# A change to a kernel

A Trainium2 kernel in Tile for eight cores. Each change is traced through the code before it is run; then its result is given, and at the end why.

## The inputs

From the reference program:

~~~python
D_MODEL = 1024
BATCH = 1
SEQ = 1024
DEPTH = 1
N_META = 16
GRID_W = 64
EXPAND = 2
D_MIX = EXPAND * D_MODEL
GLA_WIDTH = D_MIX // 2
GLA_HEADS = 4
GLA_DV = GLA_WIDTH // GLA_HEADS
GLA_DK = GLA_DV // 2
GLA_KEY_WIDTH = GLA_HEADS * GLA_DK
GLA_GATE_RANK = 16
GLA_TAU = 16.0
GLA_CHUNK = 64
NA_WIDTH = D_MIX - GLA_WIDTH
NA_HEAD_DIM = 64
NA_HEADS = NA_WIDTH // NA_HEAD_DIM
NA_WIN_H_MAX = 8
NA_WIN_W = 16
RMS_EPS = 1e-6
IN_SPLIT_WIDTHS = (GLA_KEY_WIDTH, GLA_KEY_WIDTH, GLA_WIDTH, GLA_GATE_RANK, GLA_GATE_RANK, GLA_WIDTH,
                   NA_WIDTH, NA_WIDTH, NA_WIDTH, NA_WIDTH)
D_IN_PROJ = sum(IN_SPLIT_WIDTHS)
kernel_name = "hybrid_gla_natten_meta_encoder"
_drawn_inputs = setup_float32
def setup_float32(seed: int = 0) -> dict:
    key = jax.random.key(0)
    ks = jax.random.split(key, 16)
    f32 = jnp.float32
    nrm = lambda k, s, sc: jax.random.normal(k, s, f32) * sc
    return {
        "x": nrm(ks[0], (BATCH, SEQ, D_MODEL), 1.0),
        "meta_tokens": nrm(ks[1], (N_META, D_MODEL), 1.0),
        "norm_g": 1.0 + nrm(ks[2], (DEPTH, D_MODEL), 0.02),
        "w_in": nrm(ks[3], (DEPTH, D_MODEL, D_IN_PROJ), D_MODEL ** -0.5),
        "w_decay_fwd": nrm(ks[4], (DEPTH, GLA_GATE_RANK, GLA_KEY_WIDTH), GLA_GATE_RANK ** -0.5),
        "b_decay_fwd": nrm(ks[5], (DEPTH, GLA_KEY_WIDTH), 0.1),
        "w_decay_bwd": nrm(ks[6], (DEPTH, GLA_GATE_RANK, GLA_KEY_WIDTH), GLA_GATE_RANK ** -0.5),
        "b_decay_bwd": nrm(ks[7], (DEPTH, GLA_KEY_WIDTH), 0.1),
        "gla_out_norm_g": 1.0 + nrm(ks[8], (DEPTH, GLA_DV), 0.02),
        "q_norm_g": 1.0 + nrm(ks[9], (DEPTH, NA_HEAD_DIM), 0.02),
        "k_norm_g": 1.0 + nrm(ks[10], (DEPTH, NA_HEAD_DIM), 0.02),
        "rpb": nrm(ks[11], (DEPTH, NA_HEADS, 2 * NA_WIN_H_MAX - 1, 2 * NA_WIN_W - 1), 0.02),
        "meta_bias": nrm(ks[12], (DEPTH, NA_HEADS, N_META), 0.02),
        "w_out": nrm(ks[13], (DEPTH, D_MIX, D_MODEL), D_MIX ** -0.5),
    }
def setup_float32(seed=0):
    import zlib
    import numpy as np
    out = dict(_drawn_inputs(seed))
    spreads = {}
    factors = {'norm_g': 3.417,
     'b_decay_fwd': 4.758,
     'b_decay_bwd': 4.898,
     'gla_out_norm_g': 7.612,
     'q_norm_g': 8.0,
     'k_norm_g': 8.0,
     'rpb': 8.0,
     'meta_bias': 8.0}
    for name, (base, spread) in spreads.items():
        noise = np.random.default_rng([zlib.crc32(name.encode()), seed]).standard_normal(out[name].shape)
        drawn = base * np.exp(spread * noise) if base else spread * noise
        out[name] = __import__('jax').numpy.asarray(drawn.astype(out[name].dtype))
    for name, factor in factors.items():
        out[name] = (out[name] * factor).astype(out[name].dtype)
    return out
def setup_inputs():
    return {k: jnp.asarray(v).astype(jnp.bfloat16) for k, v in setup_float32(0).items()}
~~~

## The kernel

This version passes the check below.

~~~python
from contextlib import ExitStack
import ml_dtypes
import numpy as np
import concourse.bass as bass
import concourse.tile as tile
from concourse import mybir
from concourse.libnrt import PhysicalAddress, get_dma_mask_from_physical, logical_to_physical_core_id
from concourse.masks import make_identity
BF = mybir.dt.bfloat16
F32 = mybir.dt.float32
U16 = mybir.dt.uint16
ACT = mybir.ActivationFunctionType
OP = mybir.AluOpType
AX = mybir.AxisListType
NEG = -1.0e30
GROUP = [list(range(8))]
C8 = ("core_a", "core_b", "hbm")
C4 = ("core_a", "core_b")
def input_shard_spec():
    return {
        "w_decay_fwd": (None, None, C4),
        "b_decay_fwd": (None, C4),
        "w_decay_bwd": (None, None, C4),
        "b_decay_bwd": (None, C4),
        "gla_out_norm_g": (None, "hbm"),
        "rpb": (None, C8, None, None),
        "meta_bias": (None, C8, None),
    }
def _na_masks():
    out = np.zeros((2, 3, 128, 440), np.float32)
    for cb in range(2):
        for v, (q0, k0, nr) in enumerate(((0, 0, 8), (4, 0, 11), (12, 8, 8))):
            for qr in range(4):
                r = q0 + qr
                rs = min(max(r - 4, 0), 8)
                for qc in range(32):
                    c = cb * 32 + qc
                    cs = min(max(c - 8, 0), 48)
                    m = np.full((nr, 40), NEG, np.float32)
                    for i in range(nr):
                        if rs <= k0 + i < rs + 8:
                            lo = cs - cb * 24
                            m[i, lo:lo + 16] = 0.0
                    out[cb, v, qr * 32 + 31 - qc, :nr * 40] = m.reshape(-1)
    return out
def _consts():
    blk = np.zeros((128, 128), np.float32)
    blk[:64, :64] = 1.0 / 64
    blk[64:, 64:] = 1.0 / 64
    mf = np.zeros((128, 128), np.float32)
    mb = np.zeros((128, 128), np.float32)
    for j in range(128):
        for i in range(128):
            if i // 64 == j // 64:
                mf[j, i] = float(i >= j)
                mb[j, i] = float(i <= j)
    flip = np.zeros((128, 128), np.float32)
    for q in range(128):
        flip[q // 32 * 32 + 31 - q % 32, q] = 1.0
    rep = np.zeros((128, 128), np.float32)
    for p in range(128):
        rep[p % 32, p] = 1.0
    early = np.concatenate([blk, mf, mb, mf, mb, flip, rep], axis=1)
    return early, _na_masks().transpose(2, 0, 1, 3).reshape(128, -1)
def _rev(ap):
    (p, (st, n)) = ap.ap
    return bass.AP(ap.tensor, ap.offset + (n - 1) * st, [list(p), [-st, n]])
def kernel(tc, ins, outs):
    nc = tc.nc
    V, S, G, T = nc.vector, nc.scalar, nc.gpsimd, nc.tensor
    pid = nc.sync.partition_id()
    x, win, wout = ins["x"][0], ins["w_in"][0], ins["w_out"][0]
    c_early, c_masks = _consts()
    d_early = nc.inline_tensor(c_early.astype(ml_dtypes.bfloat16), name="cearly")
    d_masks = nc.inline_tensor(c_masks.astype(ml_dtypes.bfloat16), name="cmasks")
    d_pad = nc.dram_tensor("rpbpad", [30, 96], BF)
    d_v3 = nc.dram_tensor("v3", [2, 16, 40, 128], BF)
    with tc.sbuf_pool(name="c", bufs=1) as cp, tc.sbuf_pool(name="x", bufs=1) as xp, tc.sbuf_pool(name="r", bufs=2) as rp, ExitStack() as banks:
        S.preload_act_table_set("natural_log_exp_and_others")
        pp = banks.enter_context(tc.psum_pool(name="ps1", bufs=2, reuse_waits="tile"))
        def bank(tag, bufs):
            return lambda: pp.tile([128, 512], F32, name=tag, tag=tag, bufs=bufs)
        mm, yt, tpb = bank("mm", 3), bank("y", 3), bank("tp", 2)
        def tpt():
            return tpb()[:].bitcast(BF)
        warm = cp.tile([128, 128], BF, name="warm")
        V.memset(warm[:], 0.0)
        wps = yt()
        for i in range(36):
            T.matmul(wps[:, 0:128], warm[:], warm[:], start=True, stop=True)
        ident = cp.tile([128, 128], BF, name="ident")
        make_identity(nc, ident[:])
        ones = cp.tile([128, 128], BF, name="ones")
        G.memset(ones[:], 1.0)
        mhalf = cp.tile([128, 4], F32, name="mhalf")
        G.memset(mhalf[:], -0.5)
        eps = cp.tile([128, 1], F32, name="eps")
        G.memset(eps[:], 1e-6)
        one = cp.tile([128, 1], F32, name="one")
        G.memset(one[:], 1.0)
        xm = cp.tile([16, 1024], BF, name="xm")
        xt = [xp.tile([128, 1024], BF, name=f"x{t}", offset=2048 * t) for t in range(8)]
        ngB = cp.tile([128, 1024], BF, name="ngB")
        uT = [cp.tile([128, 8, 512], BF, name=f"uT{c}") for c in range(2)]
        uTm = cp.tile([128, 8, 16], BF, name="uTm")
        cearly = cp.tile([128, 7 * 128], BF, name="cearly_s")
        def load_x(t):
            nc.sync.dma_start(out=xt[t][:], in_=x[t * 128:(t + 1) * 128, :])
        W = {}
        def load_w(name, off, n):
            w = cp.tile([128, 8, n], BF, name="w_" + name)
            nc.sync.dma_start(out=w[:], in_=win[:, bass.ds(off, n) if not isinstance(off, int) else slice(off, off + n)].rearrange("(k p) n -> p k n", p=128))
            W[name] = w
        hd = (pid // 2) * 128
        wv = cp.tile([128, 8, 256], BF, name="w_v")
        W["v"] = wv
        def load_v(i, off):
            nc.sync.dma_start(out=wv[:, :, i * 128:(i + 1) * 128], in_=win[:, bass.ds(pid * 128 + off, 128)].rearrange("(k p) n -> p k n", p=128))
        load_x(0)
        nc.sync.dma_start(out=ngB[:], in_=ins["norm_g"][0].unsqueeze(0).to_broadcast([128, 1024]))
        load_x(1)
        load_v(0, 1024)
        load_x(2)
        load_v(1, 5152)
        load_x(3)
        load_w("r", 2048, 32)
        load_w("gk", hd + 512, 128)
        load_x(4)
        load_x(5)
        load_w("gq", hd + 0, 128)
        load_x(6)
        load_x(7)
        wd2 = cp.tile([32, 256], BF, name="wd2")
        G.memset(wd2[:], 0.0)
        nc.sync.dma_start(out=wd2[0:16, 0:128], in_=ins["w_decay_fwd"][0])
        nc.sync.dma_start(out=wd2[16:32, 128:256], in_=ins["w_decay_bwd"][0])
        col = cp.tile([128, 6], BF, name="col")
        nc.sync.dma_start(out=col[:, 2:3], in_=ins["b_decay_fwd"][0].unsqueeze(1))
        nc.sync.dma_start(out=col[:, 3:4], in_=ins["b_decay_bwd"][0].unsqueeze(1))
        nc.sync.dma_start(out=cearly[:], in_=d_early[:, :])
        nc.sync.dma_start(out=xm[:], in_=ins["meta_tokens"][:, :])
        load_w("nk", pid * 128 + 4128, 128)
        load_w("nq", pid * 128 + 3104, 128)
        for i, (nm) in enumerate(("q_norm_g", "k_norm_g")):
            for hh in range(2):
                nc.sync.dma_start(out=col[64 * hh:64 * hh + 64, i:i + 1], in_=ins[nm][0].unsqueeze(1))
        nc.sync.dma_start(out=col[:, 4:5], in_=ins["gla_out_norm_g"][0].unsqueeze(1))
        colf = cp.tile([128, 8], F32, name="colf")
        V.tensor_scalar(colf[:, 2:4], col[:, 2:4], -1.0, None, OP.mult)
        V.tensor_copy(colf[:, 4:5], col[:, 4:5])
        V.tensor_copy(colf[:, 1:2], col[:, 1:2])
        V.tensor_scalar(colf[:, 0:1], col[:, 0:1], 0.125, None, OP.mult)
        wd = cp.tile([128, 2, 128], BF, name="wd")
        rpb_s = cp.tile([30, 96], BF, name="rpb_s")
        G.memset(rpb_s[:], 0.0)
        nc.sync.dma_start(out=rpb_s[:, 32:63], in_=ins["rpb"][0].rearrange("h d j -> (h d) j"))
        nc.sync.dma_start(out=d_pad[:, :], in_=rpb_s[:])
        masks = xp.tile([128, 2, 3, 440], BF, name="masks", offset=0)
        nc.sync.dma_start(out=masks[:].rearrange("p a b c -> p (a b c)"), in_=d_masks[:, :])
        Ub = [[cp.tile([128, 12, 40], BF, name=f"U{h}{cb}") for cb in range(2)] for h in range(2)]
        for h in range(2):
            for cb in range(2):
                for qr in range(4):
                    src = bass.AP(d_pad[:, :].tensor, h * 1440 + (3 - qr) * 96 + 16 - 8 * cb, [[1, 32], [96, 12], [1, 40]])
                    nc.sync.dma_start(out=Ub[h][cb][32 * qr:32 * qr + 32, :, :], in_=src)
        mbt = cp.tile([128, 2, 16], BF, name="mbt")
        nc.sync.dma_start(out=mbt[:].rearrange("p h m -> p (h m)"), in_=ins["meta_bias"][0].rearrange("h m -> (h m)").unsqueeze(0).to_broadcast([128, 32]))
        load_w("ng", pid * 128 + 6176, 128)
        load_w("gg", pid * 128 + 2080, 128)
        wo = cp.tile([128, 16, 1024], BF, name="wo")
        xres = cp.tile([128, 1024], BF, name="xres")
        m01 = cp.tile([128, 512], BF, name="m01")
        G.memset(m01[:], 1.0)
        G.memset(m01[:].rearrange("p (c i) -> p c i", i=64)[:, :, 0:1], 0.0)
        blk = cearly[:, 0:128]
        gmask = cearly[:, 128:640]
        def norm_x(xin, P, outT, alt):
            ss = rp.tile([128, 1], F32, name="ss", bufs=4)
            junk = rp.tile([128, 1024], BF, name="junk", bufs=1)
            S.activation(junk[:P], xin[:], ACT.Square, scale=1.0 / 32, accum_out=ss[:P])
            rs = rp.tile([128, 1], F32, name="rs", bufs=4)
            S.activation(ss[:P], ss[:P], ACT.Ln, bias=eps[:P])
            S.activation(rs[:P], ss[:P], ACT.Exp, scale=-0.5)
            xs = rp.tile([128, 1024], BF, name="xs", bufs=2)
            if alt:
                xg = rp.tile([128, 1024], BF, name="xg", bufs=2)
                G.tensor_tensor(xg[:P], xin[:], ngB[:P], OP.mult)
                V.tensor_scalar(xs[:P], xg[:P], rs[:P], None, OP.mult)
            else:
                V.scalar_tensor_tensor(xs[:P], xin[:], rs[:P], ngB[:P], OP.mult, OP.mult)
            tp = tpt()
            for k in range(8):
                T.transpose(tp[:, k * 128:k * 128 + P], xs[:P, k * 128:(k + 1) * 128], ident[:P, :P])
            V.tensor_copy(outT, tp[:].rearrange("p (k n) -> p k n", k=8)[:, :, 0:P])
        def fm(name, c):
            ps = mm()
            n = 16 if c == 2 else 512
            u = uTm if c == 2 else uT[c]
            for k in range(8):
                T.matmul(ps[:, :n], W[name][:, k, :], u[:, k, :], start=k == 0, stop=k == 7)
            return ps, n
        knT = [cp.tile([128, n], BF, name=f"kn{i}") for i, n in enumerate((512, 512, 16))]
        qnT = [cp.tile([128, 512], BF, name=f"qn{i}") for i in range(2)]
        def qk_norm(pre, name, c, gcol, out):
            ps, n = pre
            sq = rp.tile([128, 512], BF, name="sq")
            S.activation(sq[:, :n], ps[:, :n], ACT.Square)
            ss = yt()
            T.matmul(ss[:, :n], blk, sq[:, :n], start=True, stop=True)
            l = rp.tile([128, 512], F32, name="gs")
            S.activation(l[:, :n], ss[:, :n], ACT.Ln, bias=eps[:])
            rr = rp.tile([128, 512], F32, name="rr")
            S.activation(rr[:, :n], l[:, :n], ACT.Exp, scale=-0.5)
            if name == "nq":
                for b in range(2):
                    pv = lambda a: a[:, 256 * b:256 * (b + 1)].rearrange("p (r cb c) -> p r cb c", r=4, cb=2)
                    for cb in range(2):
                        V.scalar_tensor_tensor(out[:, 256 * b + 128 * cb:256 * b + 128 * (cb + 1)].rearrange("p (r c) -> p r c", r=4), pv(ps)[:, :, cb, :], gcol, pv(rr)[:, :, cb, :], OP.mult, OP.mult)
            else:
                V.scalar_tensor_tensor(out[:], ps[:, :n], gcol, rr[:, :n], OP.mult, OP.mult)
        gqT = [cp.tile([128, 512], BF, name=f"gq{i}") for i in range(2)]
        gkT = [cp.tile([128, n], BF, name=f"gk{i}") for i, n in enumerate((512, 512, 16))]
        qin = [[cp.tile([128, 512], BF, name=f"qin{d}{i}") for i in range(2)] for d in range(2)]
        kin = [[cp.tile([128, n], BF, name=f"kin{d}{i}") for i, n in enumerate((512, 512, 16))] for d in range(2)]
        kst = [[cp.tile([128, n], BF, name=f"kst{d}{i}") for i, n in enumerate((512, 512, 16))] for d in range(2)]
        adec = [[cp.tile([128, n], F32, name=f"a{d}{i}") for i, n in enumerate((8, 8, 1))] for d in range(2)]
        def decay(c):
            n = 16 if c == 2 else 512
            u = uTm if c == 2 else uT[c]
            ps = mm()
            for k in range(8):
                j = k % 4
                T.matmul(ps[32 * j:32 * j + 32, :n], W["r"][:, k, :], u[:, k, :], start=k < 4, stop=k >= 4, tile_position=(0, 32 * j))
            rT = rp.tile([128, 512], BF, name="rT")
            S.activation(rT[:, :n], ps[:, :n], ACT.Copy)
            for d in range(1 if c == 2 else 2):
                y = yt()
                T.matmul(y[:, :n], wd[:, d, :], rT[:, :n], start=True, stop=True)
                yc = rp.tile([128, 512], F32, name="yc")
                V.tensor_scalar(yc[:, :n], y[:, :n], colf[:, 2 + d:3 + d], 40.0, OP.add, OP.min)
                S.activation(yc[:, :n], yc[:, :n], ACT.Exp)
                S.activation(yc[:, :n], yc[:, :n], ACT.Ln, bias=one[:])
                V.scalar_tensor_tensor(yc[:, :n], y[:, :n], colf[:, 2 + d:3 + d], yc[:, :n], OP.add, OP.max)
                gs = rp.tile([128, 512], F32, name="gs")
                if d == 0:
                    V.tensor_tensor_scan(gs[:, :n], m01[:, :n], yc[:, :n], 0.0, OP.mult, OP.add)
                    last = gs[:, 15:16] if c == 2 else gs[:].rearrange("p (c i) -> p c i", i=64)[:, :, 63]
                else:
                    V.tensor_tensor_scan(_rev(gs[:, :n]), m01[:, :n], _rev(yc[:, :n]), 0.0, OP.mult, OP.add)
                    last = gs[:].rearrange("p (c i) -> p c i", i=64)[:, :, 0]
                S.activation(adec[d][c][:], last, ACT.Exp, scale=-1.0 / 16)
                ei = rp.tile([128, 512], BF, name="ei")
                S.activation(ei[:, :n], gs[:, :n], ACT.Exp, scale=1.0 / 16)
                V.tensor_tensor(kin[d][c][:], gkT[c][:], ei[:, :n], OP.mult)
                if c == 2:
                    V.tensor_scalar(kst[d][c][:], kin[d][c][:], adec[d][c][:], None, OP.mult)
                else:
                    G.tensor_tensor(kst[d][c][:].rearrange("p (c i) -> p c i", i=64), kin[d][c][:].rearrange("p (c i) -> p c i", i=64), adec[d][c][:].unsqueeze(2).to_broadcast([128, 8, 64]), OP.mult)
                if c < 2:
                    e = rp.tile([128, 512], BF, name="e")
                    S.activation(e[:], gs[:], ACT.Exp, scale=-1.0 / 16)
                    V.tensor_tensor(qin[d][c][:], gqT[c][:], e[:], OP.mult)
        def gproj(c):
            ps, n = fm("gk", c)
            S.activation(gkT[c][:], ps[:, :n], ACT.Copy)
            if c < 2:
                ps, n = fm("gq", c)
                S.activation(gqT[c][:], ps[:, :n], ACT.Copy, scale=128 ** -0.5)
        vall = cp.tile([128, 8, 256], BF, name="vall")
        vm = cp.tile([16, 256], BF, name="vm")
        def vproj(t2):
            ps = mm()
            for i in range(2):
                t = 2 * t2 + i
                for k in range(8):
                    T.matmul(ps[:, i * 256:(i + 1) * 256], uT[t // 4][:, k, (t % 4) * 128:(t % 4 + 1) * 128], wv[:, k, :], start=k == 0, stop=k == 7)
            S.activation(vall[:, 2 * t2:2 * t2 + 2, :].rearrange("p a n -> p (a n)"), ps[:], ACT.Copy, scale=0.5)
        E = mybir.EngineType
        with tc.manual_schedule(engines={E.Activation, E.DVE}):
            for t in range(8):
                norm_x(xt[t], 128, uT[t // 4][:, :, (t % 4) * 128:(t % 4 + 1) * 128], t % 2)
                if t < 4:
                    for i in range(8):
                        T.matmul(wps[:, 0:128], xt[t][:, 0:128], xt[t][:, 128:256], start=True, stop=True)
                if t in (3, 5):
                    vproj((t - 3) // 2)
        wps = mm()
        T.matmul(wps[:, 0:256], cearly[0:32, 768:896], wd2[:], start=True, stop=True)
        V.tensor_scalar(wd[:].rearrange("p d n -> p (d n)"), wps[:, 0:256], -1.0, None, OP.mult)
        gproj(0)
        decay(0)
        gproj(1)
        decay(1)
        norm_x(xm, 16, uTm[:, :, :], 0)
        gproj(2)
        decay(2)
        ps = mm()
        for i in range(2):
            for k in range(8):
                T.matmul(ps[:, i * 16:(i + 1) * 16], wv[:, k, i * 128:(i + 1) * 128], uTm[:, k, :], start=k == 0, stop=k == 7)
        vmT = rp.tile([128, 32], BF, name="vmT", bufs=1)
        V.tensor_copy(vmT[:], ps[:, 0:32])
        tp = tpt()
        for i in range(2):
            T.transpose(tp[:16, i * 128:(i + 1) * 128], vmT[:, i * 16:(i + 1) * 16], ident[:])
        V.tensor_scalar(vm[:], tp[:16, 0:256], 0.5, None, OP.mult)
        vproj(2)
        vproj(3)
        V2 = cp.tile([128, 2, 12, 128], BF, name="V2")
        G.memset(V2[0:32, :, 8:12, :], 0.0)
        for cb in range(2):
            for par in range(2):
                nc.sync.dma_start(
                    out=d_v3[cb].rearrange("(t q) c f -> q c t f", q=2)[par],
                    in_=vall[64 * par + 24 * cb:64 * par + 24 * cb + 40, :, 128:256])
        v3f = [d_v3[cb].rearrange("r c f -> (r c) f") for cb in range(2)]
        for cb in range(2):
            for s0, r0, cnt in ((0, 0, 3), (3, 4, 3), (6, 8, 2)):
                nc.sync.dma_start(out=V2[0:120, cb, s0:s0 + cnt, :], in_=v3f[cb][r0 * 40:(r0 + 3 * cnt) * 40, :].rearrange("(g p) f -> p g f", p=120))
            for s0, r0 in ((8, 6), (9, 9), (10, 13), (11, 14)):
                nc.sync.dma_start(out=V2[24:104, cb, s0, :], in_=v3f[cb][r0 * 40:(r0 + 2) * 40, :])
            for s0 in range(8, 12):
                nc.sync.dma_start(out=V2[104:120, cb, s0, :], in_=vm[:, 128:256])
        SLOTS = ((0, 1, 8), (0, 1, 2, 9), (3, 4, 5, 10), (6, 7, 11))
        for i in range(4):
            nc.sync.dma_start(out=wo[:, 4 * i:4 * i + 4, :], in_=wout[512 * i:512 * (i + 1), :].rearrange("(k p) n -> p k n", p=128))
        nc.sync.dma_start(out=xres[:], in_=x[bass.ds(pid * 128, 128), :])
        banks.close()
        pp = banks.enter_context(tc.psum_pool(name="ps2", bufs=2, reuse_waits="tile"))
        mm, yt, att, acct, tpb = bank("mm", 3), bank("ss", 1), bank("at", 1), bank("u", 2), bank("tp", 1)
        AT = [cp.tile([128, 2, 2, 128], BF, name=f"AT{i}") for i in range(4)]
        for a in AT:
            G.memset(a[:], 0.0)
        kTok = [cp.tile([128, 4, 2, 128], BF, name=f"kTok{c}") for c in range(2)]
        kTm = cp.tile([16, 128], BF, name="kTm")
        tp = tpt()
        T.transpose(tp[:16, 0:128], kst[0][2][:], ident[:])
        V.tensor_copy(kTm[:], tp[:16, 0:128])
        for c in range(2):
            tp = tpt()
            for t in range(4):
                for d in range(2):
                    T.transpose(tp[:, (t * 2 + d) * 128:(t * 2 + d + 1) * 128], kst[d][c][:, t * 128:(t + 1) * 128], ident[:])
            S.copy(kTok[c][:].rearrange("p t d n -> p (t d n)"), tp[:])
        for t2 in range(4):
            ps = att()
            for i in range(2):
                t = t2 * 2 + i
                sl = slice((t % 4) * 128, (t % 4 + 1) * 128)
                for d in range(2):
                    T.matmul(ps[:, (i * 2 + d) * 128:(i * 2 + d + 1) * 128], kin[d][t // 4][:, sl], qin[d][t // 4][:, sl], start=True, stop=True)
            V.copy_predicated(AT[t2][:].rearrange("p t d n -> p (t d n)"), gmask.bitcast(U16), ps[:])
        St = [[cp.tile([128, 128], BF, name=f"S{d}_{c}") for c in range(16)] for d in range(2)]
        um = att()
        T.matmul(um[:, 0:128], kTm[:], vm[:, 0:128], start=True, stop=True)
        V.tensor_copy(St[0][0][:], um[:, 0:128])
        for q in range(4):
            us = [acct(), acct()]
            for p in range(2):
                for d in range(2):
                    for i in range(2):
                        t = (3 - q if d else q) * 2 + i
                        T.matmul(us[p][:, (d * 2 + i) * 128:(d * 2 + i + 1) * 128], kTok[t // 4][64 * p:64 * p + 64, t % 4, d, :], vall[64 * p:64 * p + 64, t, 0:128], start=True, stop=True)
            for j in range(4):
                for d in range(2):
                    i = 3 - j if d else j
                    c = (3 - q if d else q) * 4 + i
                    if c == (0 if d else 15):
                        continue
                    uu = us[i % 2][:, (d * 2 + i // 2) * 128:(d * 2 + i // 2 + 1) * 128]
                    if d and c == 15:
                        V.tensor_copy(St[1][14][:], uu)
                    else:
                        V.scalar_tensor_tensor(St[d][c - 1 if d else c + 1][:], St[d][c][:], adec[d][c // 8][:, c % 8:c % 8 + 1], uu, OP.mult, OP.add)
        qk = [("nk", 0), ("nq", 0), ("nk", 1), ("nq", 1), ("nk", 2)]
        pre = fm(*qk[0])
        for i, (nm, c) in enumerate(qk):
            cur = pre
            pre = fm(*qk[i + 1]) if i < 4 else None
            qk_norm(cur, nm, c, colf[:, 1:2] if nm == "nk" else colf[:, 0:1], knT[c] if nm == "nk" else qnT[c])
        def silu(ps, out):
            th = rp.tile([128, 512], BF, name="ei")
            S.activation(th[:], ps, ACT.Tanh, scale=0.5)
            V.scalar_tensor_tensor(out, th[:], 1.0, ps, OP.add, OP.mult)
        gates = {(nm, c): cp.tile([128, 512], BF, name=f"s{nm}{c}") for nm in ("gg", "ng") for c in range(2)}
        for nm in ("gg", "ng"):
            for c in range(2):
                ps, _ = fm(nm, c)
                silu(ps[:], gates[nm, c][:])
        B = {}
        for v, (nr, k0) in enumerate(((8, 4), (11, 0), (8, 0))):
            for cb in range(2):
                for h in range(2):
                    b = cp.tile([128, nr * 40 + 16], BF, name=f"B{v}{cb}{h}")
                    G.tensor_tensor(b[:, :nr * 40], Ub[h][cb][:, k0:k0 + nr, :].rearrange("p r c -> p (r c)"), masks[:, cb, v, :nr * 40], OP.add)
                    G.tensor_copy(b[:, nr * 40:], mbt[:, h, :])
                    B[v, cb, h] = b
        banks.close()
        pp = banks.enter_context(tc.psum_pool(name="ps3", bufs=2, reuse_waits="tile"))
        spt, mm, acct, tpb = bank("sp", 3), bank("g", 2), bank("ob", 1), bank("tp", 2)
        sendg = cp.tile([128, 8, 130], BF, name="sendg")
        gotg = cp.tile([128, 8, 130], BF, name="gotg")
        sendn = cp.tile([128, 8, 128], BF, name="sendn")
        gotn = cp.tile([128, 8, 128], BF, name="gotn")
        def gla_out(c):
            gs = gates["gg", c]
            o = mm()
            for i in range(4):
                t = c * 4 + i
                for d in range(2):
                    T.matmul(o[:, i * 128:(i + 1) * 128], vall[:, t, 0:128], AT[t // 2][:, t % 2, d, :], start=d == 0, stop=False, skip_group_check=True)
                for p in range(2):
                    ch = 2 * t + p
                    sl = slice((i * 2 + p) * 64, (i * 2 + p + 1) * 64)
                    T.matmul(o[:, sl], St[0][ch][:], qin[0][c][:, sl], start=False, stop=ch == 15, skip_group_check=True)
                    if ch < 15:
                        T.matmul(o[:, sl], St[1][ch][:], qin[1][c][:, sl], start=False, stop=True, skip_group_check=True)
            sq = rp.tile([128, 512], BF, name="sq")
            S.activation(sq[:], o[:], ACT.Square)
            V.scalar_tensor_tensor(sendg[:, 4 * c:4 * c + 4, 0:128], o[:].rearrange("p (t n) -> p t n", t=4), colf[:, 4:5], gs[:].rearrange("p (t n) -> p t n", t=4), OP.mult, OP.mult)
            ssp = mm()
            for i in range(4):
                T.matmul(ssp[:, i:i + 1], sq[:, i * 128:(i + 1) * 128], ones[:, 0:1], start=True, stop=True)
            V.tensor_copy(sendg[:, 4 * c:4 * c + 4, 128], ssp[:, 0:4])
            V.tensor_tensor(sendg[:, 4 * c:4 * c + 4, 129], ssp[:, 0:4], sendg[:, 4 * c:4 * c + 4, 128], OP.subtract)
        def kap(h, r0, nr, cb):
            out = []
            r = r0
            while r < r0 + nr:
                c = r // 8
                n = min(r0 + nr, 8 * c + 8) - r
                out.append((r - r0, n, knT[c][64 * h:64 * h + 64, :].rearrange("p (r w) -> p r w", w=64)[:, r - 8 * c:r - 8 * c + n, 24 * cb:24 * cb + 40]))
                r += n
            return out
        BLK = ((0, 8, 0), (0, 11, 1), (4, 11, 1), (8, 8, 2))
        blk_state = {}
        item_P = {}
        def na_scores(b, x4):
            cb, h = x4 // 2, x4 % 2
            k0, nr, v = BLK[b]
            n = nr * 40
            if x4 == 0:
                blk_state[b] = (rp.tile([128, 4], F32, name="sm", bufs=2), acct())
            q = qnT[b // 2][64 * h:64 * h + 64, (b % 2 * 2 + cb) * 128:(b % 2 * 2 + cb + 1) * 128]
            sp = spt()
            T.matmul(sp[:, :n + 16], cearly[:, 640:768], B[v, cb, h][:], start=True, stop=False, skip_group_check=True)
            for off, cnt, ka in kap(h, k0, nr, cb):
                T.matmul(sp[:, off * 40:(off + cnt) * 40], q, ka, start=False, stop=False, skip_group_check=True)
            T.matmul(sp[:, n:n + 16], q, knT[2][64 * h:64 * h + 64, :], start=False, stop=True, skip_group_check=True)
            nm = rp.tile([128, 1], F32, name="nm", bufs=4)
            V.tensor_reduce(nm[:], sp[:, :n + 16], AX.X, OP.max, negate=True)
            P = rp.tile([128, 456], BF, name="P", bufs=4)
            S.activation(P[:, :n + 16], sp[:, :n + 16], ACT.Exp, bias=nm[:], accum_out=blk_state[b][0][:, x4:x4 + 1])
            item_P[b, x4] = P
        def na_values(b, x4):
            cb, h = x4 // 2, x4 % 2
            n = BLK[b][1] * 40
            slots = SLOTS[b]
            g = len(slots)
            P = item_P[b, x4]
            sm, ob = blk_state[b]
            tp = tpt()
            for i in range(g):
                c0 = 120 * i if i < g - 1 else n + 16 - 120
                T.transpose(tp[:120, i * 128:(i + 1) * 128], P[:, c0:c0 + 120], ident[:])
            PT = rp.tile([128, 4, 128], BF, name="PT", bufs=4)
            (S.copy if x4 % 2 else V.tensor_copy)(PT[:120, :g, :].rearrange("p g n -> p (g n)"), tp[:120, :g * 128])
            for i, sl in enumerate(slots):
                T.matmul(ob[:, x4 * 64:(x4 + 1) * 64], PT[:120, i, :], V2[:120, cb, sl, h * 64:(h + 1) * 64], start=i == 0, stop=i == g - 1)
            if x4 < 3:
                return
            tpo = ob[:, 256:384].bitcast(BF)
            rc = rp.tile([128, 4], F32, name="rc", bufs=2)
            V.reciprocal(rc[:], sm[:])
            og = rp.tile([128, 256], BF, name="og")
            V.tensor_tensor(og[:].rearrange("p (h n) -> p h n", h=4), ob[:, 0:256].rearrange("p (h n) -> p h n", h=4), rc[:].unsqueeze(2).to_broadcast([128, 4, 64]), OP.mult)
            for cb in range(2):
                T.transpose(tpo[:, cb * 128:(cb + 1) * 128], og[:, cb * 128:(cb + 1) * 128], ident[:])
            dst = sendn[:, 2 * b:2 * b + 2, :].rearrange("p a n -> p (a n)").rearrange("p (r cb c) -> p cb r c", r=4, cb=2)
            gv = gates["ng", b // 2][:, (b % 2) * 256:(b % 2) * 256 + 256].rearrange("p (r cb c) -> p cb r c", r=4, cb=2)
            V.tensor_tensor(dst, tpo[:, 0:256].rearrange("p (cb r c) -> p cb r c", cb=2, r=4), gv, OP.mult)
        gla_out(0)
        gla_out(1)
        with tc.collective(replica_groups=GROUP, shared_outs=[gotg[:]], sems=1) as cc:
            inc = cc.remote_dma_broadcast_einops(gotg[:], sendg[:], remote_sem=cc.sems[0], rearrange="R p S f -> S p R f")
            cc.wait_inc(cc.sems[0], inc, acquire=[gotg[:]])
        items = [(b, x4) for b in range(4) for x4 in range(4)]
        na_scores(*items[0])
        na_scores(*items[1])
        for i in range(16):
            if i + 2 < 16:
                na_scores(*items[i + 2])
            na_values(*items[i])
        sh = rp.tile([128, 4], F32, name="sh", bufs=1)
        V.tensor_reduce(sh[:], gotg[:].rearrange("p (h e) n -> p h e n", e=2)[:, :, :, 128:130], AX.XY, OP.add)
        V.tensor_scalar(sh[:], sh[:], 4.0 / 256, 1e-6, OP.mult, OP.add)
        rh = rp.tile([128, 4], F32, name="rh", bufs=1)
        G.tensor_tensor(rh[:], sh[:], mhalf[:], OP.pow)
        dg = rp.tile([128, 4, 128], BF, name="e")
        for h in range(4):
            V.tensor_scalar(dg[:, h, :], ident[:], rh[:, h:h + 1], None, OP.mult)
        R = mm()
        T.matmul(R[:], ones[:], dg[:].rearrange("p h n -> p (h n)"), start=True, stop=True)
        gn = rp.tile([128, 4, 2, 128], BF, name="xs", bufs=2)
        V.tensor_tensor(gn[:], gotg[:].rearrange("p (h e) n -> p h e n", e=2)[:, :, :, 0:128], R[:].rearrange("p (h n) -> p h n", h=4).unsqueeze(2).to_broadcast([128, 4, 2, 128]), OP.mult)
        with tc.collective(replica_groups=GROUP, shared_outs=[gotn[:]], sems=1) as cc:
            inc = cc.remote_dma_broadcast_einops(gotn[:], sendn[:], remote_sem=cc.sems[0], rearrange="R p S f -> S p R f")
            cc.wait_inc(cc.sems[0], inc, acquire=[gotn[:]])
        NQ = 4
        qw = 1024 // NQ
        allr = [xp.tile([128, 8, qw], BF, name=f"allr{i}", offset=16 * qw * i) for i in range(NQ)]
        res = [cp.tile([128, qw], BF, name=f"res{i}") for i in range(NQ)]
        accs = [mm(), mm()]
        for nh in range(2):
            cs = slice(nh * 512, (nh + 1) * 512)
            for k in range(8):
                T.matmul(accs[nh][:], gn[:, k // 2, k % 2, :], wo[:, k, cs], start=k == 0, stop=False, skip_group_check=True)
        for q in range(NQ):
            cs = slice(q * qw, (q + 1) * qw)
            a = accs[q // 2][:, (q % 2) * qw:(q % 2 + 1) * qw]
            for r in range(8):
                T.matmul(a, gotn[:, r, :], wo[:, 8 + r, cs], start=False, stop=r == 7, skip_group_check=True)
            V.tensor_tensor(res[q][:], a, xres[:, cs], OP.add)
        dst = outs[0][0].rearrange("(r p) f -> p r f", p=128)
        with tc.collective(replica_groups=GROUP, shared_outs=[a[:] for a in allr], sems=NQ) as cc:
            for arm in tc.SwitchCoreId([E.Pool, E.SP], n=128):
                rank = arm.logical % 8
                phys = [logical_to_physical_core_id(arm.logical - rank + r, arm.node_id_4, trn_type="TRN2") for r in range(8)]
                masks = [get_dma_mask_from_physical(phys[r], phys[0]) for r in range(8)]
                to = PhysicalAddress.from_phys(phys[0], node_id=arm.node_id_4)
                if rank == 0:
                    cc.wait_entry_barrier(synchronizes=[a[:] for a in allr])
                for q in range(NQ):
                    cs = slice(q * qw, (q + 1) * qw)
                    if rank == 0:
                        cc.wait_inc(cc.sems[q], sum(m.bit_count() for m in masks[1:]), acquire=[allr[q][:]])
                        nc.sync.dma_start(out=dst[:, 0, cs], in_=res[q][:])
                        nc.sync.dma_start(out=dst[:, 1:8, cs], in_=allr[q][:, 1:8, :])
                    else:
                        cc.remote_dma(allr[q][:, rank, :], res[q][:], remote_sem=cc.sems[q], pid=to.pnc, routing_id=to.rid, dma_engine_mask=masks[rank])
~~~

## The check

Each version is built for the chip and then run in the instruction-level simulator with its race detector on. The run must end, and the outputs must be finite and agree with the reference within bounds. A version can fail by a data race, a semaphore race, a deadlock, NaN or inf, wrong values, a read of memory that it has not written, or a refusal by the build. The simulator fills memory that was never written with NaN and refuses most reads of bytes that still belong to an earlier tile. Tile gives a tile its slot at its first write; tiles of one tag take their slots in the order in which the code first writes them, while other ready work may be reordered; a deadlock over slots is found when the kernel is built.

## Change 1, to the kernel above

~~~diff
--- before.py
+++ after.py
@@ -121,6 +121,7 @@
         load_x(1)
         load_v(0, 1024)
         load_x(2)
+        nc.sync.dma_start(out=xm[:], in_=ins["meta_tokens"][:, :])
         load_v(1, 5152)
         load_x(3)
         load_w("r", 2048, 32)
@@ -138,9 +139,6 @@
         nc.sync.dma_start(out=col[:, 2:3], in_=ins["b_decay_fwd"][0].unsqueeze(1))
         nc.sync.dma_start(out=col[:, 3:4], in_=ins["b_decay_bwd"][0].unsqueeze(1))
         nc.sync.dma_start(out=cearly[:], in_=d_early[:, :])
-        nc.sync.dma_start(out=xm[:], in_=ins["meta_tokens"][:, :])
-        load_w("nk", pid * 128 + 4128, 128)
-        load_w("nq", pid * 128 + 3104, 128)
         for i, (nm) in enumerate(("q_norm_g", "k_norm_g")):
             for hh in range(2):
                 nc.sync.dma_start(out=col[64 * hh:64 * hh + 64, i:i + 1], in_=ins[nm][0].unsqueeze(1))
@@ -165,6 +163,8 @@
                     nc.sync.dma_start(out=Ub[h][cb][32 * qr:32 * qr + 32, :, :], in_=src)
         mbt = cp.tile([128, 2, 16], BF, name="mbt")
         nc.sync.dma_start(out=mbt[:].rearrange("p h m -> p (h m)"), in_=ins["meta_bias"][0].rearrange("h m -> (h m)").unsqueeze(0).to_broadcast([128, 32]))
+        load_w("nk", pid * 128 + 4128, 128)
+        load_w("nq", pid * 128 + 3104, 128)
         load_w("ng", pid * 128 + 6176, 128)
         load_w("gg", pid * 128 + 2080, 128)
         wo = cp.tile([128, 16, 1024], BF, name="wo")
@@ -282,30 +282,99 @@
                 if t < 4:
                     for i in range(8):
                         T.matmul(wps[:, 0:128], xt[t][:, 0:128], xt[t][:, 128:256], start=True, stop=True)
+                if t == 3:
+                    norm_x(xm, 16, uTm[:, :, :], 0)
                 if t in (3, 5):
                     vproj((t - 3) // 2)
         wps = mm()
         T.matmul(wps[:, 0:256], cearly[0:32, 768:896], wd2[:], start=True, stop=True)
         V.tensor_scalar(wd[:].rearrange("p d n -> p (d n)"), wps[:, 0:256], -1.0, None, OP.mult)
+        AT = [cp.tile([128, 2, 2, 128], BF, name=f"AT{i}") for i in range(4)]
+        for a in AT:
+            G.memset(a[:], 0.0)
+        kTok = [cp.tile([128, 4, 2, 128], BF, name=f"kTok{c}") for c in range(2)]
+        kTm = cp.tile([16, 128], BF, name="kTm")
+        St = [[cp.tile([128, 128], BF, name=f"S{d}_{c}") for c in range(16)] for d in range(2)]
+        def meta_values():
+            ps = mm()
+            for i in range(2):
+                for k in range(8):
+                    T.matmul(ps[:, i * 16:(i + 1) * 16], wv[:, k, i * 128:(i + 1) * 128], uTm[:, k, :], start=k == 0, stop=k == 7)
+            vmT = rp.tile([128, 32], BF, name="vmT", bufs=1)
+            S.copy(vmT[:], ps[:, 0:32])
+            tp = tpt()
+            for i in range(2):
+                T.transpose(tp[:16, i * 128:(i + 1) * 128], vmT[:, i * 16:(i + 1) * 16], ident[:])
+            S.activation(vm[:], tp[:16, 0:256], ACT.Copy, scale=0.5)
+        def meta_state():
+            tp = tpt()
+            T.transpose(tp[:16, 0:128], kst[0][2][:], ident[:])
+            V.tensor_copy(kTm[:], tp[:16, 0:128])
+            um = acct()
+            T.matmul(um[:, 0:128], kTm[:], vm[:, 0:128], start=True, stop=True)
+            V.tensor_copy(St[0][0][:], um[:, 0:128])
+        def token_major_keys(c):
+            tp = tpt()
+            for t in range(4):
+                for d in range(2):
+                    T.transpose(tp[:, (t * 2 + d) * 128:(t * 2 + d + 1) * 128], kst[d][c][:, t * 128:(t + 1) * 128], ident[:])
+            S.copy(kTok[c][:].rearrange("p t d n -> p (t d n)"), tp[:])
+        def intra(t2):
+            ps = acct()
+            for i in range(2):
+                t = t2 * 2 + i
+                sl = slice((t % 4) * 128, (t % 4 + 1) * 128)
+                for d in range(2):
+                    T.matmul(ps[:, (i * 2 + d) * 128:(i * 2 + d + 1) * 128], kin[d][t // 4][:, sl], qin[d][t // 4][:, sl], start=True, stop=True)
+            V.copy_predicated(AT[t2][:].rearrange("p t d n -> p (t d n)"), gmask.bitcast(U16), ps[:])
+        def updates(d, q):
+            us = acct()
+            for p in range(2):
+                for i in range(2):
+                    t = q * 2 + i
+                    T.matmul(us[:, (i * 2 + p) * 128:(i * 2 + p + 1) * 128], kTok[t // 4][64 * p:64 * p + 64, t % 4, d, :], vall[64 * p:64 * p + 64, t, 0:128], start=True, stop=True)
+            return us
+        def state(d, c, us):
+            if c == (0 if d else 15):
+                return
+            uu = us[:, (c % 4) * 128:(c % 4 + 1) * 128]
+            if d and c == 15:
+                V.tensor_copy(St[1][14][:], uu)
+            else:
+                V.scalar_tensor_tensor(St[d][c - 1 if d else c + 1][:], St[d][c][:], adec[d][c // 8][:, c % 8:c % 8 + 1], uu, OP.mult, OP.add)
+        banks.close()
+        pp = banks.enter_context(tc.psum_pool(name="ps2", bufs=2, reuse_waits="tile"))
+        mm, yt, acct, tpb = bank("mm", 3), bank("y", 2), bank("u", 2), bank("tp", 1)
+        meta_values()
+        gproj(2)
+        decay(2)
         gproj(0)
         decay(0)
+        meta_state()
+        token_major_keys(0)
+        for q in range(2):
+            us = updates(0, q)
+            for j in range(4):
+                state(0, 4 * q + j, us)
         gproj(1)
         decay(1)
-        norm_x(xm, 16, uTm[:, :, :], 0)
-        gproj(2)
-        decay(2)
-        ps = mm()
-        for i in range(2):
-            for k in range(8):
-                T.matmul(ps[:, i * 16:(i + 1) * 16], wv[:, k, i * 128:(i + 1) * 128], uTm[:, k, :], start=k == 0, stop=k == 7)
-        vmT = rp.tile([128, 32], BF, name="vmT", bufs=1)
-        V.tensor_copy(vmT[:], ps[:, 0:32])
-        tp = tpt()
-        for i in range(2):
-            T.transpose(tp[:16, i * 128:(i + 1) * 128], vmT[:, i * 16:(i + 1) * 16], ident[:])
-        V.tensor_scalar(vm[:], tp[:16, 0:256], 0.5, None, OP.mult)
+        intra(0)
+        intra(1)
         vproj(2)
         vproj(3)
+        token_major_keys(1)
+        for q in range(2, 4):
+            ub = updates(1, 5 - q)
+            uf = updates(0, q)
+            for j in range(4):
+                state(1, 4 * (5 - q) + 3 - j, ub)
+                state(0, 4 * q + j, uf)
+        intra(2)
+        intra(3)
+        for q in range(2):
+            ub = updates(1, 1 - q)
+            for j in range(4):
+                state(1, 4 * (1 - q) + 3 - j, ub)
         V2 = cp.tile([128, 2, 12, 128], BF, name="V2")
         G.memset(V2[0:32, :, 8:12, :], 0.0)
         for cb in range(2):
@@ -328,50 +397,6 @@
         banks.close()
         pp = banks.enter_context(tc.psum_pool(name="ps2", bufs=2, reuse_waits="tile"))
         mm, yt, att, acct, tpb = bank("mm", 3), bank("ss", 1), bank("at", 1), bank("u", 2), bank("tp", 1)
-        AT = [cp.tile([128, 2, 2, 128], BF, name=f"AT{i}") for i in range(4)]
-        for a in AT:
-            G.memset(a[:], 0.0)
-        kTok = [cp.tile([128, 4, 2, 128], BF, name=f"kTok{c}") for c in range(2)]
-        kTm = cp.tile([16, 128], BF, name="kTm")
-        tp = tpt()
-        T.transpose(tp[:16, 0:128], kst[0][2][:], ident[:])
-        V.tensor_copy(kTm[:], tp[:16, 0:128])
-        for c in range(2):
-            tp = tpt()
-            for t in range(4):
-                for d in range(2):
-                    T.transpose(tp[:, (t * 2 + d) * 128:(t * 2 + d + 1) * 128], kst[d][c][:, t * 128:(t + 1) * 128], ident[:])
-            S.copy(kTok[c][:].rearrange("p t d n -> p (t d n)"), tp[:])
-        for t2 in range(4):
-            ps = att()
-            for i in range(2):
-                t = t2 * 2 + i
-                sl = slice((t % 4) * 128, (t % 4 + 1) * 128)
-                for d in range(2):
-                    T.matmul(ps[:, (i * 2 + d) * 128:(i * 2 + d + 1) * 128], kin[d][t // 4][:, sl], qin[d][t // 4][:, sl], start=True, stop=True)
-            V.copy_predicated(AT[t2][:].rearrange("p t d n -> p (t d n)"), gmask.bitcast(U16), ps[:])
-        St = [[cp.tile([128, 128], BF, name=f"S{d}_{c}") for c in range(16)] for d in range(2)]
-        um = att()
-        T.matmul(um[:, 0:128], kTm[:], vm[:, 0:128], start=True, stop=True)
-        V.tensor_copy(St[0][0][:], um[:, 0:128])
-        for q in range(4):
-            us = [acct(), acct()]
-            for p in range(2):
-                for d in range(2):
-                    for i in range(2):
-                        t = (3 - q if d else q) * 2 + i
-                        T.matmul(us[p][:, (d * 2 + i) * 128:(d * 2 + i + 1) * 128], kTok[t // 4][64 * p:64 * p + 64, t % 4, d, :], vall[64 * p:64 * p + 64, t, 0:128], start=True, stop=True)
-            for j in range(4):
-                for d in range(2):
-                    i = 3 - j if d else j
-                    c = (3 - q if d else q) * 4 + i
-                    if c == (0 if d else 15):
-                        continue
-                    uu = us[i % 2][:, (d * 2 + i // 2) * 128:(d * 2 + i // 2 + 1) * 128]
-                    if d and c == 15:
-                        V.tensor_copy(St[1][14][:], uu)
-                    else:
-                        V.scalar_tensor_tensor(St[d][c - 1 if d else c + 1][:], St[d][c][:], adec[d][c // 8][:, c % 8:c % 8 + 1], uu, OP.mult, OP.add)
         qk = [("nk", 0), ("nq", 0), ("nk", 1), ("nq", 1), ("nk", 2)]
         pre = fm(*qk[0])
         for i, (nm, c) in enumerate(qk):
~~~

### Trace

1. The diff, hunk by hunk.
   - The `xm` load moves up, between `load_x(2)` and `load_v(1, 5152)`.
   - The loads `nk` and `nq` move behind the `mbt` load, so behind the `masks` DMA.
   - `norm_x(xm, 16, ...)` moves into the manual-schedule block at `t == 3`. It uses tags `ss`, `junk`, `rs`, `xs` and `tp`.
   - `AT`, `kTok`, `kTm` and `St` are created earlier, with the same shapes in `cp`.
   - New helpers: `meta_values`, `meta_state`, `token_major_keys`, `intra`, `updates`, `state`.
   - `ps1` closes early. A pool is opened with mm 3, y 2, u 2, tp 1.
   - Projection order becomes 2, 0, 1, with state updates interleaved.
   - The state block behind the later `ps2` is deleted.
   - `updates` puts both values of `p` into one `acct()` tile; the deleted code had `us = [acct(), acct()]`, indexed by `p`.

2. Loads. `xm` is written by its DMA before `norm_x(xm)` reads it, and `ngB` is loaded earlier still. `masks` sits at offset 0 of `xp` over x0, x1 and x2 (2*3*440*2 = 5280 bytes), so it needs those tiles released by their `norm_x` and by the extra matmuls. Can `nk` behind it block those? The first reader of `W["nk"]` is `fm(*qk[0])`, far later, and x0..x2 need `ngB`, `ident` and PSUM, not `W["nk"]`. There is no cycle.

3. `norm_x(xm)` at `t == 3`. It takes `xs` (2 slots), `junk` (1) and `tp` (2 in `ps1`). The previous `junk` is dead after its Square, and earlier `xs` tiles are released by PE transposes already issued. `uTm[:, :, :]` is `[128, 8, 16]`, which matches `tp` viewed with `0:P`, P = 16. The next instruction in Activation order is either the evacuation in `vproj(0)`, which depends on uT tiles 0 and 1, or the next norm. It closes.

4. Pools and names. The lambdas read `pp` when called, and the helpers read `mm`, `acct` and `tpb` when called, all after they are rebound. Banks: 3+2+2+1 = 8, all of PSUM. `decay` takes one `y` at a time, with 2 slots. `acct` is called in `meta_state` only after its new binding. The name `ps2` is used by two pools in sequence, the first closed before the second opens; whether a repeated pool name matters is not visible in the printed lines.

5. `meta_values`. Two groups lie in columns 0:16 and 16:32 of one bank. The first has stopped before the second starts; per the Trainium skill's PSUM page a start clears bits and not data, so columns 0:16 survive. All operands there are 128 rows. `S.copy` and `S.activation(vm[:], ..., scale=0.5)` read PSUM and write SBUF, which is legal for ScalarE. `vm` was created beside `vall`, and its write precedes `meta_state`.

6. Data order for the state. `decay(2)` writes `kst[0][2]`, and `meta_state` reads it after `decay(0)`. `token_major_keys(0)` needs `kst[0][0]` and `kst[1][0]`, both from `decay(0)`. `updates(0, 0)` reads `vall` tiles 0 and 1, and `updates(0, 1)` reads tiles 2 and 3: `vproj(0)` and `vproj(1)` ran at t = 3 and t = 5. Tiles 4..7 come from `vproj(2)` and `vproj(3)` before the q = 2, 3 loop.

7. Index check. Chunk c = 4q + 2i + p, and `updates` writes column block i*2+p, which equals c % 4 as read in `state`. Forward: c = 0..7, then 8..11 and 12..14, with 15 skipped; St[0][0] comes from `meta_state`. Backward: q = 2 gives `updates(1, 3)`, c = 15..12, where 15 copies into St[1][14]; q = 3 gives c = 11..8, writing St[1][7]; the last loop takes c = 7..1 and skips 0. Every `St` that is read has been written, and each `adec` is ready by then.

8. Slots of `u`. Two are in use: `ub` and `uf` both live at q = 2. The next `ub` needs the old `ub` released by `state(1, 12)`, which depends only on earlier work. `intra` releases its slot after `copy_predicated`. There is no cycle.

9. Now the banks in `updates`. One call, d = 0, q = 0, has `us = acct()`, one 2 KiB bank. Matmuls in issue order:
   - p=0, i=0: rows 0:64 of `kTok[0][..., 0, 0, :]` and `vall`, to columns 0:128.
   - p=0, i=1: rows 0:64, to columns 256:384.
   - p=1, i=0: rows 64:128, to columns 128:256.
   - p=1, i=1: rows 64:128, to columns 384:512.

   The operands' start partition picks the row tile, 0 or 64. So the second and third matmuls are on different row tiles, with output on all 128 partitions of the same bank. Are they ordered? No wait lies between them: both are TensorE, the columns are disjoint, and no other engine touches `us` until all four are issued.

10. Does PE program order suffice? The Trainium skill's TensorE page says matmuls start and complete in program order, but also that matmuls on distinct row groups run concurrently, starting about 4 ns apart. The PSUM page says different row tiles may not access one PSUM bank at the same time, that the ISA does not restrict this, that software must synchronise, and that two TensorE writes from different row tiles of one tiling mode into one bank × quadrant raise the collision error at 4 or more fp32 columns. Here there are 128 columns. Tile gives two TensorE instructions queue order only, which is not enough in exactly this case.

11. Does another row-tile pair in the surrounding code share a bank? The deleted loop wrote p = 0 to `us[0]` and p = 1 to `us[1]`, two tiles and so two banks. `na_scores` uses one `h`, hence one half-row tile, per `sp`, next to one full 128-row matmul. `decay` splits columns, not rows. `intra`, `meta_state` and `token_major_keys` use one row placement per bank. So `updates` alone mixes row tiles 0 and 64 of one tiling mode in one bank, in all eight calls.

12. Remaining places. `copy_predicated` in `intra` has the same shapes as before, and `AT` is zeroed by GpSimd before it. SBUF tiles are the same set, so space does not grow. The later `ps2` still provides `mm` and `yt` for `qk_norm`; its `att` and `acct` simply go unused.

13. Weighing. Indices, slots, lifetimes and load order all hold. The one fault is in `updates`: two row tiles of TensorE write one bank with nothing between them, on every schedule, from the first call. It is a PSUM bank conflict between unordered accesses, which the race detector is forecast to report before any value is compared. The residual doubt is whether the simulator models conflicts within TensorE.

Verdict before the run: it fails with a data race (chance of passing: 17 in 100).

### Result

The version failed with a data race.

~~~text
concourse.bass_interp.WorkerRaceCondition: Worker process crashed during simulation: 1 (exit code 1), 2 (exit code 1), 3 (exit code 1), 4 (exit code 1), 5 (exit code 1), 6 (exit code 1), 7 (exit code 1), 8 (exit code 1)
Worker 1 raised bass_rust.PsumBankConflict: PSUM bank conflict (core 0): PE WRITE(u_718) and the earlier PE WRITE(u_718) both use PSUM bank 7, partitions 0-31, and nothing orders them: the earlier instruction is PE instruction #608 and engine PE is only synchronized with PE instructions through #604. PSUM collision: two Tensor Engine matmuls from different row tiles (stationary operands at SBUF partitions 0 and 64, tiling mode 64x128) write the same PSUM bank quadrant (partitions 0-127 and 0-127) without ordering. The PE array runs different row tiles of one tiling mode concurrently; on trn2 t [cut]
Prior Instruction I-720 :  PE Matmult out=[dt.float32@u_718_set+256:[[512, 128], [1, 128]]] in=[dt.bfloat16@vall_286_set+256:[[2048, 64], [1, 128]], dt.bfloat16@kTok0_540_set+256:[[1024, 64], [1, 128]]] start_tensor_calc=True stop_tensor_calc=True tile_size=(64, 128) tile_position=(0, 0) ldweights=False  layer=timed_kernel
Current Instruction I-721 :  PE Matmult out=[dt.float32@u_718_set+128:[[512, 128], [1, 128]]] in=[dt.bfloat16@vall_286_set+131072:[[2048, 64], [1, 128]], dt.bfloat16@kTok0_540_set+65536:[[1024, 64], [1, 128]]] start_tensor_calc=True stop_tensor_calc=True tile_size=(64, 128) tile_position=(64, 0) ldweights=False  layer=timed_kernel
Prior Instruction Traceback:
File "kernel.py", line 356, in kernel
us = updates(0, q)
File "kernel.py", line 335, in updates
T.matmul(us[:, (i * 2 + p) * 128:(i * 2 + p + 1) * 128], kTok[t // 4][64 * p:64 * p + 64, t % 4, d, :], vall[64 * p:64 * p + 64, t, 0:128], start=True, stop=True)
~~~

## Trying a fix

Steps 9 to 11 found it: I-720 (row tile 0, column 256) and I-721 (row tile 64, column 128) both write u_718 in PSUM bank 7. The message is cut after "on trn2 t". A repair can give each p its own bank, with only two u slots.

~~~diff
--- before.py
+++ after.py
@@ -328,15 +328,16 @@
                     T.matmul(ps[:, (i * 2 + d) * 128:(i * 2 + d + 1) * 128], kin[d][t // 4][:, sl], qin[d][t // 4][:, sl], start=True, stop=True)
             V.copy_predicated(AT[t2][:].rearrange("p t d n -> p (t d n)"), gmask.bitcast(U16), ps[:])
-        def updates(d, q):
-            us = acct()
+        def updates(*work):
+            us = [acct(), acct()]
             for p in range(2):
-                for i in range(2):
-                    t = q * 2 + i
-                    T.matmul(us[:, (i * 2 + p) * 128:(i * 2 + p + 1) * 128], kTok[t // 4][64 * p:64 * p + 64, t % 4, d, :], vall[64 * p:64 * p + 64, t, 0:128], start=True, stop=True)
+                for s, (d, q) in enumerate(work):
+                    for i in range(2):
+                        t = q * 2 + i
+                        T.matmul(us[p][:, (s * 2 + i) * 128:(s * 2 + i + 1) * 128], kTok[t // 4][64 * p:64 * p + 64, t % 4, d, :], vall[64 * p:64 * p + 64, t, 0:128], start=True, stop=True)
             return us
-        def state(d, c, us):
+        def state(d, c, us, s=0):
             if c == (0 if d else 15):
                 return
-            uu = us[:, (c % 4) * 128:(c % 4 + 1) * 128]
+            uu = us[c % 2][:, (s * 2 + c % 4 // 2) * 128:(s * 2 + c % 4 // 2 + 1) * 128]
             if d and c == 15:
                 V.tensor_copy(St[1][14][:], uu)
@@ -354,5 +355,5 @@
         token_major_keys(0)
         for q in range(2):
-            us = updates(0, q)
+            us = updates((0, q))
             for j in range(4):
                 state(0, 4 * q + j, us)
@@ -365,15 +366,14 @@
         token_major_keys(1)
         for q in range(2, 4):
-            ub = updates(1, 5 - q)
-            uf = updates(0, q)
+            us = updates((1, 5 - q), (0, q))
             for j in range(4):
-                state(1, 4 * (5 - q) + 3 - j, ub)
-                state(0, 4 * q + j, uf)
+                state(1, 4 * (5 - q) + 3 - j, us)
+                state(0, 4 * q + j, us, 1)
         intra(2)
         intra(3)
         for q in range(2):
-            ub = updates(1, 1 - q)
+            us = updates((1, 1 - q))
             for j in range(4):
-                state(1, 4 * (1 - q) + 3 - j, ub)
+                state(1, 4 * (1 - q) + 3 - j, us)
         V2 = cp.tile([128, 2, 12, 128], BF, name="V2")
         G.memset(V2[0:32, :, 8:12, :], 0.0)
~~~

Each live bank now receives one row tile, and chunk 4q + 2i + p is read from us[p], block s * 2 + i. The middle loop packs both directions into the same two tiles, so the u count stays 2 and each pair waits only on earlier state steps. The unread forward chunk 15 leaves a last write without a reader, but the intra calls and their DVE copies come before the next row-tiled pair. A later fault hidden by the early stop remains possible. Chance of passing: 85 in 100.

The patched version passed the check.

The run confirms that the separate tiles per `p` end the reported conflict and that the slot order and values hold; no chip ran it. The patch cures the fault. It gives up some overlap: each `updates` call takes both `u` slots, so in the first and last loops the second call can fill its first tile only after the last read of one tile of the pair before it. "waits only on earlier state steps" is false: the first pair also waits for the copy in `meta_state`, and later ones for the copies in `intra`. No other printed place needs mending.

## Why change 1 failed

The deciding rule comes from the Trainium skill's PSUM page: TensorE writes from different row tiles of one tiling mode may not meet unordered in one bank and quadrant, and disjoint columns do not exempt them. Before the change, the two tiles of `us = [acct(), acct()]`, indexed by `p`, kept the row tiles in separate banks. A chip would be expected to raise the collision error too, since that page measured it for such writes; this kernel was not run on one.

The trace in hindsight. Step 9 decided it by listing the four matmuls in issue order and naming the switch between row tiles, and step 10 supplied the rule. The eight calls of step 11 recount as 2 + 4 + 2; the patched version makes six, because its middle loop joins both directions in one call. The result settles the doubt of step 13: the detector does model conflicts within TensorE. It also settles that of step 4: simulation began, so two successive pools named `ps2` did not stop the build.

To carry over. When a change merges PSUM tiles that took matmuls from different operand start partitions, list the matmuls per bank with their row tile and tiling mode: two row tiles of one tiling mode in one bank quadrant need separate tiles or an ordering, even at disjoint columns.
